# A change to a kernel

A Trainium2 kernel in Tile. Each change is traced through the code before it is run; then its result is given, and at the end why.

## The inputs

From the reference program:

~~~python
D_MODEL = 1024
BATCH = 1
SEQ = 256
DEPTH = 4
CHUNK = 64
N_MIXERS = 3
S5_GROUP = 16
S5_GROUPS = D_MODEL // S5_GROUP
S5_STATE = 64
S5_DT_MIN = 0.001
S5_DT_MAX = 0.1
DA_HEAD_DIM = 64
DA_HEADS = D_MODEL // (2 * DA_HEAD_DIM)
ROPE_THETA = 10000.0
Q_BLOCK = 128
POOL_WINDOWS = (2, 4, 8, 16)
POOL_GROUP = D_MODEL // len(POOL_WINDOWS)
D_FF = 4 * D_MODEL
EPS = 1e-6
N_S5 = (DEPTH + 2) // 3
N_DA = (DEPTH + 1) // 3
N_POOL = DEPTH // 3
kernel_name = 'hybrid_s5_diffattn_pool_stream_encoder'
_drawn_inputs = setup_inputs
def setup_inputs(seed: int = 0) -> dict:
    key = jax.random.key(seed)
    ks = iter(jax.random.split(key, 32))
    f32 = jnp.float32
    def nrm(shape, scale):
        return jax.random.normal(next(ks), shape, f32) * scale
    D, G, P, H = D_MODEL, S5_GROUPS, S5_STATE, S5_GROUP
    x = nrm((BATCH, SEQ, D), 1.0)
    norm_mix = 1.0 + nrm((DEPTH, D), 0.02)
    norm_mlp = 1.0 + nrm((DEPTH, D), 0.02)
    norm_final = 1.0 + nrm((D,), 0.02)
    s5_w_in = nrm((N_S5, D, D), D ** -0.5)
    s5_lam_re = -0.5 + nrm((N_S5, G, P), 0.01)
    s5_lam_im = math.pi * jnp.arange(P, dtype=f32) + nrm((N_S5, G, P), 0.01)
    s5_log_step = jax.random.uniform(next(ks), (N_S5, G), f32, math.log(S5_DT_MIN), math.log(S5_DT_MAX))
    s5_b_re = nrm((N_S5, G, P, H), (2 * H) ** -0.5)
    s5_b_im = nrm((N_S5, G, P, H), (2 * H) ** -0.5)
    s5_c_re = nrm((N_S5, G, H, P), 0.5)
    s5_c_im = nrm((N_S5, G, H, P), 0.5)
    s5_d = nrm((N_S5, D), 1.0)
    s5_w_gate = nrm((N_S5, D, D), D ** -0.5)
    s5_w_out = nrm((N_S5, D, D), D ** -0.5)
    da_w_qkv = nrm((N_DA, D, 3 * D), D ** -0.5)
    da_lam_q1 = nrm((N_DA, DA_HEAD_DIM), 0.1)
    da_lam_k1 = nrm((N_DA, DA_HEAD_DIM), 0.1)
    da_lam_q2 = nrm((N_DA, DA_HEAD_DIM), 0.1)
    da_lam_k2 = nrm((N_DA, DA_HEAD_DIM), 0.1)
    da_subln = 1.0 + nrm((N_DA, 2 * DA_HEAD_DIM), 0.02)
    da_w_o = nrm((N_DA, D, D), D ** -0.5)
    pool_w = nrm((N_POOL, len(POOL_WINDOWS), POOL_GROUP, POOL_GROUP), POOL_GROUP ** -0.5)
    pool_scale = 1.0 + nrm((N_POOL, D), 0.1)
    mlp_w1 = nrm((DEPTH, D, D_FF), D ** -0.5)
    mlp_w2 = nrm((DEPTH, D_FF, D), D_FF ** -0.5)
    return {'x': x, 'norm_mix': norm_mix, 'norm_mlp': norm_mlp, 'norm_final': norm_final,
            's5_w_in': s5_w_in, 's5_lam_re': s5_lam_re, 's5_lam_im': s5_lam_im, 's5_log_step': s5_log_step,
            's5_b_re': s5_b_re, 's5_b_im': s5_b_im, 's5_c_re': s5_c_re, 's5_c_im': s5_c_im, 's5_d': s5_d,
            's5_w_gate': s5_w_gate, 's5_w_out': s5_w_out,
            'da_w_qkv': da_w_qkv, 'da_lam_q1': da_lam_q1, 'da_lam_k1': da_lam_k1, 'da_lam_q2': da_lam_q2,
            'da_lam_k2': da_lam_k2, 'da_subln': da_subln, 'da_w_o': da_w_o,
            'pool_w': pool_w, 'pool_scale': pool_scale, 'mlp_w1': mlp_w1, 'mlp_w2': mlp_w2}
def setup_inputs(seed=0):
    import zlib
    import numpy as np
    out = dict(_drawn_inputs(seed))
    spreads = {}
    factors = {'norm_mix': 3.608, 'norm_final': 2.991, 's5_lam_re': 8.0, 'da_subln': 7.229}
    for name, (base, spread) in spreads.items():
        noise = np.random.default_rng([zlib.crc32(name.encode()), seed]).standard_normal(out[name].shape)
        drawn = base * np.exp(spread * noise) if base else spread * noise
        out[name] = jnp.asarray(drawn.astype(out[name].dtype))
    for name, factor in factors.items():
        out[name] = (out[name] * factor).astype(out[name].dtype)
    return out
~~~

## The kernel

This version passes the check below. Parts that the changes do not touch are left out, as marked.

~~~python
import math
from contextlib import ExitStack
import numpy as np
import concourse.bass as bass
import concourse.tile as tile
from concourse import mybir
F32 = mybir.dt.float32
F32R = mybir.dt.float32r
I32 = mybir.dt.int32
AF = mybir.ActivationFunctionType
ALU = mybir.AluOpType
AX = mybir.AxisListType
D = 1024
NT = 2
EPS = 1e-6
HEADS = 8
NFF = 8
PHASES = [(k, i) for i in range(4) for k in ("mix", "mlp")]
LAM_INIT = 0.8 - 0.6 * math.exp(-0.3 * 1)
POOL_WINDOWS = (2, 4, 8, 16)
NEG = -1e30
def mlp_order():
    o = [("A", 0, 0), ("A", 1, 0), ("A", 0, 1), ("A", 1, 1), ("C", 0, 0), ("C", 0, 1)]
    for c in range(2, NFF):
        o += [("A", c, 0), ("A", c, 1), ("C", c - 1, 0), ("C", c - 1, 1)]
    return o + [("C", NFF - 1, 0), ("C", NFF - 1, 1)]
WEIGHTS = {"g": "s5_w_in", "e": "s5_w_gate", "w": "s5_w_out"}
def plan():
    out = []
    def blocks(name, i, order):
        for n, kh in order:
            for u in range(2):
                out.append((name, i, 512 * kh + 256 * u, 512 * n))
    for phase, i in PHASES:
        if phase == "mlp":
            for kind, c, h in mlp_order():
                blocks(*(("mlp_w1", i, [(c, h)]) if kind == "A" else ("mlp_w2", i, [(h, c)])))
        elif i % 3 == 0:
            j = i // 3
            unit = {}
            for w in SEQ[j].split():
                if w[0] in WEIGHTS:
                    k = unit[w] = unit.get(w, -1) + 1
                    a, b = (512, 256) if w[0] == "g" else (256, 512)
                    out.append((WEIGHTS[w[0]], j, a * k, b * int(w[1])))
        elif i % 3 == 1:
            unit = {}
            for w in SEQ[2].split():
                if w[0] in "gw":
                    k = unit[w] = unit.get(w, -1) + 1
                    out.append(("da_w_qkv" if w[0] == "g" else "da_w_o", 0, 256 * k, 512 * int(w[1])))
        else:
            blocks("pool_w", 0, [(0, 0)])
    return out
M2, M4 = 11, 12
GW = (512, 512)
def whole(name, i, row):
    return name == "s5_w_in" and i == 0 or name == "s5_w_gate" and row < GW[i]
SEQ = {2: "g0 g0 g2 g0 g0 l g2 g2 g2 r00 g1 r20 g1 r01 r21 a01 a00 a10 g1 a11 g3 g3 t00 g1 t01 t10 g3 g3 g4 g4 r10 r30 r31 r11 t11 a02 a13 a03 g4 g4 b00 b01 a12 t03 g5 g5 t13 b11 n00 b10 t02 g5 g5 b03 t12 b13 n10 b02 b12 w0 w1 n01 w1 n11 w0 w0 w0 w1 w1",
       0: "f0 g0 p g2 i0 f1 g1 g0 s0 g1 S0 i1 V0 V1 s1 m0 o1 o0 S1 T0 g2 c0 m1 i2 c1 y0 T1 g3 o2 V2 S2 g3 i3 V3 y1 s2 T2 z0 m2 o3 e0 c2 z1 e1 T3 S3 s3 m3 c3 y2 e1 e0 z2 y3 e0 z3 e1 e0 e1 w0 w0 w0 w1 w0 w1 w1 w1",
       1: "g0 g3 g0 T0 K0 K1 V0 g1 m0 T1 g1 K2 V1 g2 g2 m1 c0 V2 c1 y0 g3 H2 m2 V3 c2 y1 K3 z0 m3 L2 z1 H3 c3 L3 e0 e1 y2 e0 e1 z2 y3 e0 z3 e1 e0 e1 w1 w0 w0 w0 w0 w1 w1 w1"}
class Net:
    def __init__(self, ctx, tc, io):
        self.tc, self.nc, self.io = tc, tc.nc, io
        self.sb = ctx.enter_context(tc.tile_pool(name="sb", bufs=1))
        self.pp = ctx.enter_context(tc.tile_pool(name="pp", bufs=8, space=bass.MemoryType.PSUM))
        self.dram = ctx.enter_context(tc.tile_pool(name="dram", bufs=1, space=bass.MemoryType.DRAM))
        self.y = {}
        self.part = "start"
        self.count = 0
        self.now = 0.0
        self.later = []
        self.seq = 0
        self.plan = plan()
        self.n_units = len(self.plan)
        self.pin = False
        self.loaded, self.split, self.used = [], [], 0
    def t(self, shape, tag, bufs=1, dt=F32):
        self.count += 1
        return self.sb.tile(shape, dt, name=f"{self.part}_{tag}_{self.count}", tag=tag, bufs=bufs)
    def bank(self):
        self.count += 1
        return self.pp.tile([128, 512], F32, name=f"{self.part}_ps_{self.count}", tag="ps")
    def m2(self, shape, dt=F32):
        return self.t(shape, "m2", M2, dt)
    def m4(self, shape, dt=F32):
        return self.t(shape, "m4", M4, dt)
    def defer(self, delay, fn, label=None):
        self.seq += 1
        self.later.append((self.now + delay, self.seq, fn, label))
        self.later.sort(key=lambda v: v[:2])
    def pe(self, us):
        self.now += us
    def poll(self):
        while self.later and self.later[0][0] <= self.now:
            self.later.pop(0)[2]()
    def flush(self, *labels):
        while any(v[3] in labels for v in self.later):
            self.later.pop(0)[2]()
    def mm(self, *a, **k):
        i = self.nc.tensor.matmul(*a, **k)
        if self.pin: self.tc.keep_in_program_order(i)
    def tr(self, *a):
        i = self.nc.tensor.transpose(*a)
        if self.pin: self.tc.keep_in_program_order(i)
    def tt(self, out, a, b, op, eng=None):
        (eng or self.nc.vector).tensor_tensor(out=out, in0=a, in1=b, op=op)
    def ts(self, out, a, s1, op0, s2=None, op1=None, eng=None):
        if op1 is None:
            (eng or self.nc.vector).tensor_scalar(out=out, in0=a, scalar1=s1, scalar2=None, op0=op0)
        else:
            (eng or self.nc.vector).tensor_scalar(out=out, in0=a, scalar1=s1, scalar2=s2, op0=op0, op1=op1)
    def stt(self, out, a, s, b, op0, op1):
        self.nc.vector.scalar_tensor_tensor(out=out, in0=a, scalar=s, in1=b, op0=op0, op1=op1)
    def exp(self, out, x, shape, tag):
        a, n, r, q, u, v, w = (self.t(shape, f"{tag}{k}") for k in range(7))
# ... lines 117 to 133 left out
    RAW, AHEAD = 3, 2
    def load(self):
        raw = self.t([128, 1024], "raw", self.RAW)
        self.nc.sync.dma_start(out=raw, in_=self.io["wts"][len(self.loaded)])
        self.loaded.append(raw)
    def fetch(self):
        nc = self.nc
        while len(self.split) < min(self.used + self.AHEAD, self.n_units):
            while len(self.loaded) < min(len(self.split) + self.RAW, self.n_units):
                self.load()
            raw = self.loaded[len(self.split)]
            if whole(*self.plan[len(self.split)][:3]):
                self.split.append((raw, None))
                continue
            hi = self.t([128, 1024], "whi", self.AHEAD + 1, F32R)
            lo = self.t([128, 1024], "wlo", self.AHEAD + 1, F32R)
            for q in range(2):
                s = slice(512 * q, 512 * q + 512)
                nc.scalar.copy(hi[:, s], raw[:, s])
                self.tt(lo[:, s], raw[:, s], hi[:, s].bitcast(F32), ALU.subtract)
            self.split.append((hi, lo))
    def weights(self):
        self.fetch()
        u = self.split[self.used]
        self.used += 1
        self.fetch()
        return u
    def mm3(self, out, sh, sl, mh, ml, start, stop):
        mm = self.mm
        mm(out, sh, mh, start=start, stop=False, skip_group_check=True)
        mm(out, sh, ml, start=False, stop=False, skip_group_check=True)
        mm(out, sl, mh, start=False, stop=stop, skip_group_check=True)
        self.pe(0.64 * mh.free_size() / 512)
    def gemm_unit(self, xT, u, banks, first, last):
        xh, xl = xT
        hi, lo = self.weights()
        for t in range(NT):
# ... lines 171 to 179 left out
            self.poll()
    def gemm_quarter(self, xT, bank, first, last):
        xh, xl = xT
        hi, lo = self.weights()
        for t in range(NT):
            o = bank[:, 256 * t:256 * t + 256]
            for j in range(4):
                s = slice(256 * j, 256 * j + 256)
                a, b = first and t == 0 and j == 0, last and t == NT - 1 and j == 3
                if lo is None:
                    self.mm(o, xh[:, j, t], hi[:, s], start=a, stop=b, skip_group_check=True)
                    self.pe(0.43)
                else:
                    self.mm3(o, xh[:, j, t], xl[:, j, t], hi[:, s], lo[:, s], start=a, stop=b)
            self.poll()
# ... lines 195 to 211 left out
    def operand(self):
        return tuple(self.m4([128, 4, NT, 128], F32R) for _ in range(2))
    def split_T(self, xT, src, t, scale=None):
        nc = self.nc
        ps = self.bank()
        for q in range(4):
            self.tr(ps[:, 128 * q:128 * q + 128], src[:, 128 * q:128 * q + 128], self.ident)
            self.pe(0.113)
        for q in range(4):
            v = ps[:, 128 * q:128 * q + 128]
            nc.scalar.activation(out=xT[0][:, q, t], in_=v, func=AF.Copy, scale=scale[:, q:q + 1])
            self.stt(xT[1][:, q, t], v, scale[:, q:q + 1], xT[0][:, q, t].bitcast(F32), ALU.mult, ALU.subtract)
# ... lines 224 to 238 left out
    def normed(self, n, t, sub, delay=1.5):
        if n == 0 and t == 0:
            self.xT = [None, None]
        xT = self.xT
        def go():
            if t == 0:
                xT[n] = self.operand()
            self.split_T(xT[n], self.x[t][:, 512 * n:512 * n + 512], t, self.gcol[:, sub, 4 * n:4 * n + 4])
            self.stat(t, n)
        self.defer(delay, go, ("xT", n))
# ... lines 249 to 309 left out
    def cmul(self, outr, outi, ar, ai, br, bi, tmp):
        t1, t2, t3, t4 = tmp
        self.tt(t1, ar, br, ALU.mult)
        self.tt(t2, ai, bi, ALU.mult)
        self.tt(t3, ar, bi, ALU.mult)
        self.tt(t4, ai, br, ALU.mult)
        self.tt(outr, t1, t2, ALU.subtract)
        self.tt(outi, t3, t4, ALU.add)
    def csq(self, outr, outi, r, i, tmp):
        t1, t2 = tmp
        self.tt(t1, r, r, ALU.mult)
        self.tt(t2, i, i, ALU.mult)
        self.stt(outi, r, 2.0, i, ALU.mult, ALU.mult)
        self.tt(outr, t1, t2, ALU.subtract)
    def rounded(self, out, a, s):
        self.ts(out, a, s, ALU.mult, 12582912.0, ALU.add)
        self.ts(out, out, 12582912.0, ALU.subtract)
    def s5_start(self, l):
        self.tables[l] = {} if l else dict(half=0, bc=self.bc)
        yield from self.s5_params(l, self.tables[l])
    def s5_parts(self, l, P, q):
        tb = P[q]
        return [tb["O"], tb["T"], tb["ph"][:, 1:3], tb["rho"]]
    def s5_put(self, l, q):
        P = self.tables[l]
        P["kept", q] = []
        for a in self.s5_parts(l, P, q):
            self.count += 1
            d = self.dram.tile(list(a.shape), F32, name=f"kept_{self.count}")
            self.nc.scalar.dma_start(out=d, in_=a)
            P["kept", q].append(d)
    def s5_get(self, l, q, part):
        P = self.tables[l]
# ... lines 343 to 356 left out
    def s5_params(self, l, P):
        nc = self.nc
        S = [128, 32]
        sm = lambda q: self.t(S, "q_" + q)
        if l:
            p = self.m2([128, 3, 32])
            nc.sync.dma_start(out=p, in_=self.io["s5p"][l])
        else:
            p = self.prm
        lr, dt, mag, r, li = *(sm(q) for q in ("lr", "dt", "mag", "r")), p[:, 1]
        sc = self.t([128, 2, 32], "q_sc")
        pr, pi = (self.t([128, 5, 32], "q_p" + q) for q in "ri")
        nc.vector.memset(pr[:, 4], 1.0)
        nc.vector.memset(pi[:, 4], 0.0)
        self.ts(lr, p[:, 0], -1e-4, ALU.min)
        self.exp(dt, p[:, 2], S, "ex")
# ... lines 373 to 378 left out
        self.rounded(k, th, 1.0 / (2 * math.pi))
        c1 = 6.28125
        c2 = float(np.float32(round((2 * math.pi - c1) * 2 ** 21) / 2 ** 21))
        c3 = 2 * math.pi - c1 - c2
        for q, c in enumerate((c1, c2, c3)):
            self.stt(r, k, -c, r if q else th, ALU.mult, ALU.add)
        a = self.t([128, 2, 32], "q_a")
# ... lines 386 to 394 left out
        self.tt(den, d1, d2, ALU.add)
        nc.vector.reciprocal(out=den, in_=den)
        self.tt(lrd, lr, den, ALU.mult)
        self.tt(lid, li, den, ALU.mult)
# ... lines 399 to 414 left out
        b = [f.unsqueeze(1).broadcast_to([128, 4, 32]) for f in (fr, fi)]
        self.cmul(ch(wa, 0), ch(wa, 1), pr[:, 1:5], pi[:, 1:5], b[0], b[1], [self.m2([128, 4, 32]) for _ in range(4)])
        nc.scalar.mul(wb[:, :, 0], wa[:, :, 1], -1.0)
        nc.scalar.copy(wb[:, :, 1], wa[:, :, 0])
        yield
        self.csq(pr[:, 0], pi[:, 0], pr[:, 2], pi[:, 2], [sm("u0"), sm("u1")])
        nc.scalar.copy(ch(pa, 0), pr[:, 3::-1])
        nc.scalar.mul(ch(pa, 1), pi[:, 3::-1], -1.0)
        nc.scalar.mul(ch(pb, 0), pi[:, 3::-1], -1.0)
# ... lines 424 to 429 left out
        P.update(wa=wa, wb=wb, pa=pa, pb=pb, rho=rho, tau=tau)
    def whole_of(self, g):
        for _ in g:
            pass
    def halves(self, f):
        for g in range(2):
            f(g, slice(64 * g, 64 * g + 64))
    def s5_bc(self, l, P, q):
        if P.get("half") != q // 2:
            P["half"] = q // 2
            bc = self.m4([128, 4, 16, 16])
            self.nc.sync.dma_start(out=bc, in_=self.io["s5bc"][l, q // 2])
            P["bc"] = bc
        jb = slice(8 * (q % 2), 8 * (q % 2) + 8)
        return [P["bc"][:, a, jb] for a in range(4)]
    def products(self, b, wa, wb):
        S = [128, 8, 8, 16]
        tmp = [self.m4(S) for _ in range(2)]
        for o, x, y in zip(tmp, b, (wa, wb)):
            self.tt(o, x.unsqueeze(2).broadcast_to(S), y.rearrange("p j x k -> p j (x k)").unsqueeze(3).broadcast_to(S),
                    ALU.mult)
            yield
        return tmp
    def s5_in_table(self, l, P, q):
        nc = self.nc
        b = self.s5_bc(l, P, q)
        js = slice(8 * q, 8 * q + 8)
        ba = self.ba[q % 2]
        d, e = yield from self.products(b[0:2], P["wa"][:, js], P["wb"][:, js])
        self.tt(d, d, e, ALU.add)
        yield
        if self.swapped(l, q):
            d = d.rearrange("p j (x k) h -> p (j x) k h", x=2)
            self.halves(lambda g, p: nc.scalar.copy(ba[p].rearrange("p j x k g h -> p (j x) k g h")[:, :, 3, g], d[p, :, 3]))
            m = self.m4([128, 2, 32, 16])
            nc.vector.transpose(out=m.rearrange("p i c f -> p f i c"),
                                in_=d.rearrange("p f (i k) h -> p f i (k h)", i=2))
            self.count += 1
            P["swap", q] = self.dram.tile([128, 2, 32, 16], F32, name=f"kept_{self.count}")
            nc.sync.dma_start(out=P["swap", q], in_=m)
        else:
            d = d.rearrange("p j x h -> p (j x) h")
            self.halves(lambda g, p: nc.scalar.copy(ba[p].rearrange("p j x k g h -> p (j x k) g h")[:, :, g], d[p]))
        P[q] = self.s5_late(l, q)
    def swapped(self, l, q):
        return l == 1
    def s5_late(self, l, q, d=None):
        nc = self.nc
        ba, T = self.ba[q % 2], self.T[q % 2]
        js = slice(8 * q, 8 * q + 8)
        tb = dict(d=d, O=self.O[q % 2], T=T)
        def states():
            st = self.st[q % 2]
            for ri in range(2):
                for b in range(2):
                    ps = self.bank()
                    for j in range(4):
                        self.tr(ps[:, 128 * j:128 * j + 128],
                                ba[:, 4 * b + j, ri].rearrange("p k g h -> p (k g h)"), self.ident)
                        self.pe(0.113)
                    nc.scalar.copy(st.rearrange("p m (j x) -> p j m x", x=2)[:, 4 * b:4 * b + 4, :, ri],
                                   ps.rearrange("p (j m) -> p j m", j=4))
        def fetch():
            st = self.st[q % 2]
            kept = self.tables[l]["swap", q].rearrange("(b k h) i c f -> b k h i (c f)", b=4, k=2)
            for k in range(4):
                for g in range(2):
                    r = 32 * k + 16 * g
                    nc.sync.dma_start(out=st[r:r + 16, 64 * g:64 * g + 64].rearrange("p (b c) f -> p b (c f)", b=2),
                                      in_=kept[2 * g:2 * g + 2, k % 2, :, k // 2].rearrange("b h f -> h b f"))
        def outputs():
            d = tb["d"]
            dd = self.t([32, 8, 32], "dd")
            self.tt(dd, self.ident[0:32, 0:32].unsqueeze(1).broadcast_to([32, 8, 32]),
                    self.dsk[:, l, js].unsqueeze(2).broadcast_to([32, 8, 32]), ALU.mult, nc.gpsimd)
            ps = self.bank()
            for j in range(8):
                for ri in range(2):
                    self.mm(ps[0:32, 64 * j:64 * j + 64], ba[:, j, ri, 3].rearrange("p g h -> p (g h)"),
                            d[:, j, ri, 0:4].rearrange("p k h -> p (k h)"), start=ri == 0, stop=ri == 1)
                self.pe(0.22)
            v = ps[0:32].rearrange("p (j x) -> p j x", j=8)
            for g in range(2):
                nc.scalar.activation(out=T[0:32, :, g], in_=v, func=AF.Copy, scale=self.gmask[:, g:g + 1])
            self.tt(T[0:32, :, :, 0:16], T[0:32, :, :, 0:16], dd.rearrange("p j (g h) -> p j g h", g=2), ALU.add)
            for s in range(1, 4):
                nc.scalar.copy(T[32 * s:32 * s + 32, :, :, 16 * s:64], T[0:32, :, :, 0:64 - 16 * s])
        tb.update(S=fetch if self.swapped(l, q) else states, T_=outputs)
        return tb
    def s5_out_table(self, l, P, q):
        nc = self.nc
        c = [P["bc"][:, a, 8 * (q % 2):8 * (q % 2) + 8] for a in (2, 3)]
        js = slice(8 * q, 8 * q + 8)
        O = self.O[q % 2]
        d = self.t([128, 8, 2, 5, 16], "cad", 2)
        nc.scalar.copy(d[:, :, 0, 0], c[0])
        nc.scalar.mul(d[:, :, 1, 0], c[1], -1.0)
        e, f = yield from self.products(c, P["pa"][:, js], P["pb"][:, js])
        e, f = (v.rearrange("p j (x k) h -> p (j x) (k h)", x=2) for v in (e, f))
        self.tt(d.rearrange("p j x k h -> p (j x) (k h)")[:, :, 16:80], e, f, ALU.add)
        for x in range(2):
            yield
            self.halves(lambda g, p: nc.scalar.copy(O[64 * x:64 * x + 64, :, g],
                                                    d[p, :, x, 1:5].rearrange("p j k h -> p j (k h)")))
        P[q]["d"] = d
    def s5_small_tables(self, l, P, q):
        nc = self.nc
        js = slice(8 * q, 8 * q + 8)
        f, n, a = (self.m2([128, 8, 64]) for _ in range(3))
        self.tt(f, self.chunk.unsqueeze(1).broadcast_to([128, 8, 64]),
                P["tau"][:, js].unsqueeze(2).broadcast_to([128, 8, 64]), ALU.mult)
        yield
        self.ts(n, f, 12582912.0, ALU.add, 12582912.0, ALU.subtract)
        self.tt(f, f, n, ALU.subtract)
        nc.scalar.activation(out=a, in_=f, func=AF.Abs)
        yield
        turn = 6.283185
        ph = self.t([128, 3, 8, 64], "ph", 2)
        nc.scalar.activation(out=ph[:, 0], in_=f, func=AF.Sin, scale=-turn)
        nc.scalar.activation(out=ph[:, 1], in_=a, func=AF.Sin, scale=-turn, bias=self.hpi[:, 0:1])
        nc.scalar.activation(out=ph[:, 2], in_=f, func=AF.Sin, scale=turn)
        yield
        rho = self.t([128, 8, 64], "rho", 2)
        nc.scalar.copy(rho, P["rho"][:, js].unsqueeze(2).broadcast_to([128, 8, 64]))
        nc.gpsimd.memset(rho[:, :, 0:1], 0.0)
        P[q].update(ph=ph, rho=rho)
    def s5_state(self, l, P, q, V):
        tb = P[q]
        tb["sb"] = []
        for ri in range(2):
            ps = self.bank()
            for j in range(8):
                self.mm(ps[:, 64 * j:64 * j + 64], self.st[q % 2][:, :, 2 * j + ri], V[:, :, j], start=True, stop=True)
                self.pe(0.213)
            tb["sb"].append(ps.rearrange("p (j c) -> p j c", j=8))
    def s5_chain(self, l, P, q):
        nc = self.nc
        tb = P[q]
        sb = tb["sb"]
        S = [128, 2, 8, 64]
        turn = tb["ph"]
        m = [self.m4(S) for _ in range(2)]
        for a in range(2):
            self.tt(m[a], sb[a].unsqueeze(1).broadcast_to(S), turn[:, a:a + 2], ALU.mult)
        self.tt(m[0], m[0], m[1], ALU.add)
        G = self.m4(S)
        fl = lambda a: a.rearrange("p j c -> p (j c)")
        for a in range(2):
            nc.vector.tensor_tensor_scan(out=fl(G[:, a]), data0=fl(tb["rho"]), data1=fl(m[0][:, a]), initial=0.0,
                                         op0=ALU.mult, op1=ALU.add)
        w = slice(0, 63)
        m = [self.m4(S) for _ in range(2)]
        for a in range(2):
            self.tt(m[a][:, :, :, w], G[:, a, :, w].unsqueeze(1).broadcast_to([128, 2, 8, 63]),
                    turn[:, a:a + 2, :, w], ALU.mult)
        tb["h"] = h = self.m4(S)
        nc.gpsimd.memset(h[:, :, :, 0:1], 0.0)
        for g in range(2):
            for x in range(2):
                p = slice(64 * g, 64 * g + 64)
                self.tt(h[64 * x:64 * x + 64, g, :, 1:64], m[0][p, x, :, w], m[1][p, x, :, w], ALU.add)
    def s5_out(self, l, P, q, V):
        nc = self.nc
        tb = P[q]
        ps = self.bank()
        for j in range(8):
            o = ps[:, 64 * j:64 * j + 64]
            self.mm(o, tb["T"][:, j].rearrange("p g x -> p (g x)"), V[:, :, j], start=True, stop=False,
                    skip_group_check=True)
            for g in range(2):
                self.mm(o[64 * g:64 * g + 64], tb["O"][:, j, g], tb["h"][:, g, j], start=False, stop=g == 1,
                        skip_group_check=True)
            self.pe(0.43)
        Z = self.m2([128, NT, 8, 32])
        nc.scalar.activation(out=Z.rearrange("p t j c -> p j t c"),
                             in_=ps.rearrange("p (j t c) -> p j t c", j=8, t=NT), func=AF.Gelu_apprx_tanh)
        z = self.m2([128, NT, 2, 128])
        for t in range(NT):
            nc.vector.transpose(out=z[:, t].rearrange("p k (j h) -> p j k h", j=8),
                                in_=Z[:, t].rearrange("p j c -> p (j c)"))
        tb["z"] = z
    def s5_z(self, l, P, q, zT, zf):
        nc = self.nc
        z = P[q]["z"]
        pt = self.bank()
        o = pt.rearrange("p (g t a k c) -> p g t a k c", g=2, t=NT, a=2, k=2)
        for t in range(NT):
            for k in range(2):
                self.tr(o[:, :, t, :, k], z[:, t, k], self.ident)
                self.pe(0.113)
        ks = slice(2 * (q % 2), 2 * (q % 2) + 2)
        fl = lambda a: a.rearrange("p k t c -> p (k t c)")
        hf = q // 2
        one = whole("s5_w_gate", l, 512 * hf)
        if q % 2 == 0:
            zf[hf] = self.m4([128, 4, NT, 128])
            zT[hf] = (zf[hf], None) if one else self.operand()
        if not one:
            nc.scalar.copy(fl(zT[hf][0][:, ks]), pt)
            self.tt(fl(zT[hf][1][:, ks]), pt, fl(zT[hf][0][:, ks]).bitcast(F32), ALU.subtract)
        nc.scalar.copy(fl(zf[hf][:, ks]), pt)
    def s5(self, l, done):
        nc = self.nc
        self.pin = True
        V, P = {}, self.tables.get(l)
        zT, zf = [None, None], [None, None]
        sT, gate = [None, None], {}
        win, seen = {}, {}
        def step(c, q):
            P = self.tables.get(l)
            if l and f"{c}{q}" in self.done:
                return
            if c == "p":
                self.whole_of(self.s5_start(l))
            elif c == "f":
                self.first(q)
            elif c == "i":
                self.whole_of(self.s5_in_table(l, P, q))
            elif c == "o":
                self.whole_of(self.s5_out_table(l, P, q))
            elif c == "s":
                self.whole_of(self.s5_small_tables(l, P, q))
            elif c == "S":
                P[q]["S"]()
            elif c == "T":
                P[q]["T_"]()
            elif c in "KHL":
                self.s5_get(l, q, "KHL".index(c))
            elif c == "g":
                k = seen[c, q] = seen.get((c, q), -1) + 1
                self.flush(("xT", k))
                if k == 0:
                    win[q] = self.bank()
                self.gemm_quarter(self.xT[k], win[q], k == 0, k == 1)
            elif c == "V":
                V[q] = self.m2([128, NT, 8, 32])
                u = self.m2([128, 512])
                for t in range(NT):
                    s = slice(256 * t, 256 * t + 256)
                    nc.scalar.activation(out=u[:, s], in_=win[q][:, s], func=AF.Copy, scale=self.rstd[t])
                    nc.vector.transpose(out=V[q][:, t].rearrange("p j c -> p (j c)"), in_=u[:, s])
            elif c == "m":
                self.s5_state(l, P, q, V[q])
            elif c == "c":
                self.s5_chain(l, P, q)
            elif c == "y":
                self.s5_out(l, P, q, V[q])
            elif c == "z":
                self.s5_z(l, P, q, zT, zf)
            elif c == "e":
                n = q
                k = seen[c, n] = seen.get((c, n), -1) + 1
                if k == 0:
                    gate[n] = [self.bank() for _ in range(2)]
                self.gemm_T_unit(zT[k // 2], k % 2, gate[n], k == 0, k == 3)
                if k == 3:
                    sT[n] = self.operand()
                    for b in range(2):
                        sg = self.m2([128, 512])
                        fl = lambda a: a.rearrange("p k t c -> p (k t c)")
                        ks = slice(2 * b, 2 * b + 2)
                        nc.scalar.activation(out=sg, in_=gate[n][b], func=AF.Sigmoid)
                        self.tt(sg, sg, fl(zf[n][:, 2 * b:2 * b + 2]), ALU.mult)
                        nc.scalar.copy(fl(sT[n][0][:, ks]), sg)
                        self.tt(fl(sT[n][1][:, ks]), sg, fl(sT[n][0][:, ks]).bitcast(F32), ALU.subtract)
            elif c == "w":
                k = seen[c, q] = seen.get((c, q), -1) + 1
                if k == 0:
                    win[q] = [self.bank() for _ in range(NT)]
                self.gemm_unit(sT[k // 2], k % 2, win[q], k == 0, k == 3)
                if k == 3:
# ... lines 701 to 704 left out
        for w in SEQ[l].split():
            step(w[0], int(w[1:] or 0))
        self.pin = False
    def attn_rope(self, n, banks):
        self.roped = getattr(self, "roped", {})
        for t in range(NT):
            ps = banks[t].rearrange("p (m a e) -> p m a e", m=8, a=2)
            A, B = self.m2([128, 8, 2, 32]), self.m2([128, 8, 2, 32])
            cb = self.rr[t][:, 0:1].unsqueeze(1).broadcast_to([128, 8, 2, 32])
            sb = self.rr[t][:, 1].unsqueeze(1).broadcast_to([128, 8, 32])
            self.tt(A, ps, cb, ALU.mult)
            self.stt(B[:, :, 0], ps[:, :, 1], -1.0, sb, ALU.mult, ALU.mult)
            self.tt(B[:, :, 1], ps[:, :, 0], sb, ALU.mult)
            self.tt(A, A, B, ALU.add)
            self.roped[n, t] = A
    def attn_turn(self, n, t, qk):
        Af = self.roped[n, t].rearrange("p m a e -> p (m a e)")
        pt = self.bank()
        for h in range(4):
            self.tr(pt[:, 128 * h:128 * h + 128], Af[:, 128 * h:128 * h + 128], self.ident)
            self.pe(0.113)
        key = n // 2, n % 2
        if key not in qk:
            qk[key] = self.m4([128, 4, NT, 128])
        self.nc.scalar.copy(qk[key][:, :, t], pt.rearrange("p (h c) -> p h c", h=4))
    def attn_scores(self, t, h0, st):
        nc = self.nc
        nk = t + 1
        w = 128 * nk
        qT, kT = st["qk"][0, h0 // 4], st["qk"][1, h0 // 4]
        own = slice(128 * t, 128 * t + 128)
        mx, sums = self.t([128, 2, 2], "mx", 4), self.t([128, 2, 2], "sums", 4)
        p = []
        for m in range(2):
            ps = self.bank()
            pv = ps[:, 0:2 * w].rearrange("p (h k) -> p h k", h=2)
            d = slice(64 * m, 64 * m + 64)
            for e in range(2):
                self.mm(pv[:, e], qT[d, h0 % 4 + e, t], kT[d, h0 % 4 + e, 0:nk].rearrange("p t c -> p (t c)"),
                        start=True, stop=True)
                self.pe(0.213 * nk)
            self.tt(pv[:, :, own], pv[:, :, own], st["mask"].unsqueeze(1).broadcast_to([128, 2, 128]), ALU.add)
            nc.vector.tensor_reduce(out=mx[:, m], in_=pv, axis=AX.X, op=ALU.max)
            self.ts(mx[:, m], mx[:, m], -0.125, ALU.mult)
            pm = self.m2([128, 2, w])
            for e in range(2):
                nc.scalar.activation(out=pm[:, e], in_=pv[:, e], func=AF.Exp, bias=mx[:, m, e:e + 1], scale=0.125,
                                     accum_out=sums[:, m, e:e + 1])
            p.append(pm)
        r2, c = self.t([128, 2, 2], "r2", 10), self.t([128, 2], "cc", 4)
        nc.vector.reciprocal(out=r2, in_=sums)
        self.stt(c, sums[:, 0], st["nlam"], r2[:, 1], ALU.mult, ALU.mult)
        a = self.m2([128, 2, w])
        for e in range(2):
            self.stt(a[:, e], p[1][:, e], c[:, e:e + 1], p[0][:, e], ALU.mult, ALU.add)
        st[t, h0] = a, r2
    def attn_swap(self, t, h0, st):
        a, r2 = st[t, h0]
        nk = t + 1
        w = 128 * nk
        pt = self.bank()
        for e in range(2):
            for k in range(nk):
                self.tr(pt[:, w * e + 128 * k:w * e + 128 * k + 128], a[:, e, 128 * k:128 * k + 128], self.ident)
                self.pe(0.113)
        aT = self.m2([128, 2, nk, 128])
        self.nc.scalar.copy(aT.rearrange("p e k c -> p (e k c)"), pt[:, 0:2 * w])
        st[t, h0] = aT, r2
    def attn_product(self, t, h0, st):
        nc = self.nc
        aT, r2 = st[t, h0]
        nk = t + 1
        v = st["v"]
        po = self.bank()
        for e in range(2):
# ... lines 780 to 789 left out
        e0 = h0 % 4
# ... lines 791 to 801 left out
    def attn(self, done):
# ... lines 803 to 812 left out
        st = dict(qk=qk, v=v, mask=mask, nlam=nlam, o={})
        oT = [None, None]
        def unit(key, xT, need):
            k = seen[key] = seen.get(key, -1) + 1
            self.flush((need, k // 2))
            if k == 0:
                win[key] = [self.bank() for _ in range(NT)]
            self.gemm_unit(xT[k // 2], k % 2, win[key], k == 0, k == 3)
            return k == 3
        def step(c, a, b):
            if c == "l":
                self.tt(lp, lq[:, 0:2], lq[:, 2:4], ALU.mult)
                nc.vector.tensor_reduce(out=ls, in_=lp, axis=AX.X, op=ALU.add)
                self.exp(le, ls, [128, 2], "el")
                self.tt(nlam, le[:, 1:2], le[:, 0:1], ALU.subtract)
                self.ts(nlam, nlam, -LAM_INIT, ALU.add)
            elif c == "g":
                if unit(("g", a), self.xT, "xT"):
                    if len(qk) == 0 and "rr" not in st:
                        st["rr"] = True
                        for t in range(NT):
                            self.ts(self.rr[t], rope[:, t], self.rstd[t], ALU.mult)
                    if a < 4:
                        self.attn_rope(a, win["g", a])
                    else:
                        for t in range(NT):
                            if v[t] is None:
                                v[t] = self.m4([128, D])
                            nc.scalar.activation(out=v[t][:, 512 * (a - 4):512 * (a - 4) + 512], in_=win["g", a][t],
                                                 func=AF.Copy, scale=self.rstd[t])
            elif c == "r":
                self.attn_turn(a, b, qk)
            elif c == "a":
                self.attn_scores(a, 2 * b, st)
            elif c == "t":
                self.attn_swap(a, 2 * b, st)
            elif c == "b":
                self.attn_product(a, 2 * b, st)
            elif c == "n":
                if oT[b] is None:
                    oT[b] = self.operand()
                self.split_T(oT[b], st["o"][a, b].rearrange("p h e -> p (h e)"), a, self.subln)
            elif c == "w":
                if unit(("w", a), oT, "oT"):
                    for t in range(NT):
                        xs = self.x[t][:, 512 * a:512 * a + 512]
                        self.tt(xs, win["w", a][t], xs, ALU.add)
                        done(a, t)
        self.pin = True
        for w in SEQ[2].split():
            step(w[0], int(w[1:2] or 0), int(w[2:3] or 0))
        self.pin = False
    def pool(self, sub, done):
        nc = self.nc
        scale = self.m4([128, D])
        nc.scalar.dma_start(out=scale, in_=self.io["pscale"])
        pT = [self.operand() for _ in range(2)]
        g = self.gcol[:, sub]
        bands, banks = [], []
        for w in range(2):
            b = self.m4([128, 2, 384])
            nc.scalar.dma_start(out=b, in_=self.io["band"][:, 2 * w:2 * w + 2])
            bands += [b[:, 0], b[:, 1]]
        for t in range(NT):
            for w in range(4):
                b = bands[w][:, 0:256] if t == 0 else bands[w][:, 256:384]
                self.ts(b, b, self.rstd[t], ALU.mult)
                if t == 0:
                    banks.append(self.bank())
                for j in range(2):
                    c = slice(256 * w + 128 * j, 256 * w + 128 * j + 128)
                    o = banks[w][:, 256 * j:256 * j + 256]
                    self.mm(o if t == 0 else o[:, 128:256], self.x[t][:, c], b, start=t == 0 and j == 0,
                            stop=t == 1 and j == 1, skip_group_check=True)
                    self.pe(0.43 - 0.21 * t)
        for w in range(4):
            for j in range(2):
# ... lines 890 to 894 left out
        for u in range(2):
            hi, lo = self.weights()
            banks = [self.bank() for _ in range(NT)]
            for t in range(NT):
                for gg in range(2):
# ... lines 900 to 905 left out
            for t in range(NT):
                y = self.m2([128, 512])
                cs = slice(512 * u, 512 * u + 512)
                self.tt(y, banks[t], scale[:, cs], ALU.mult)
                self.tt(self.x[t][:, cs], self.x[t][:, cs], y, ALU.add)
                done(u, t)
    def build(self):
        nc, io = self.nc, self.io
        self.x = [self.t([128, D], f"x{t}") for t in range(NT)]
        xv = io["x"].rearrange("(t c s) d -> t s c d", t=NT, s=4)
        self.ident = self.t([128, 128], "ident")
        cols = self.t([128, 9, 8], "gcol")
        self.prm = self.t([128, 3, 32], "prm", 1)
        nc.scalar.dma_start(out=self.ident, in_=io["ident"])
        nc.scalar.dma_start(out=cols, in_=io["cols"])
        for n in range(2):
            for t in range(NT):
                if (n, t) == (0, 0):
                    nc.sync.dma_start(out=self.prm, in_=io["s5p"][0])
                nc.sync.dma_start(out=self.x[t][:, 512 * n:512 * n + 512], in_=xv[t, :, :, 512 * n:512 * n + 512])
            self.load()
            if n == 0:
                self.bc = self.m4([128, 4, 16, 16])
                nc.sync.dma_start(out=self.bc, in_=io["s5bc"][0, 0])
        self.gcol = cols
        self.dsk, self.chunk = self.t([32, 2, 32], "dsk"), self.t([128, 64], "chunk")
        self.gmask = self.t([32, 2], "gmask")
        nc.sync.dma_start(out=self.dsk, in_=io["dskip"])
        nc.sync.dma_start(out=self.chunk, in_=io["chunk"])
        nc.sync.dma_start(out=self.gmask, in_=io["gmask"])
        self.mhalf, self.hpi = self.t([128, 1], "mhalf"), self.t([128, 1], "hpi")
        nc.gpsimd.memset(self.mhalf, -0.5)
        nc.gpsimd.memset(self.hpi, math.pi / 2)
        nc.scalar.activation(out=self.t([128, 1], "warm"), in_=self.mhalf, func=AF.Sin)
        self.ba = [self.t([128, 8, 2, 4, 2, 16], f"ba{b}") for b in range(2)]
        self.st = [self.t([128, 128, 16], f"st{b}") for b in range(2)]
        self.O = [self.t([128, 8, 2, 64], f"O{b}") for b in range(2)]
        self.T = [self.t([128, 8, 2, 64], f"T{b}") for b in range(2)]
        for a in (self.ba[0], self.T[0], self.ba[1], self.T[1]):
            nc.gpsimd.memset(a, 0.0)
        self.subln = self.t([128, 4], "subln")
        self.ts(self.subln, cols[:, 8, 0:4], 1.0 - LAM_INIT, ALU.mult, eng=nc.gpsimd)
        self.ss, self.rstd, self.rstd2 = ([None, None] for _ in range(3))
        self.xT = [None, None]
        self.tables = {}
        self.done = set()
        for phase, i in PHASES:
            self.part = f"{phase}{i}"
            if phase == "mix":
                after = lambda n, t, s=2 * i + 1: self.normed(n, t, s)
                if i % 3 == 0:
                    self.s5(i // 3, after)
                elif i % 3 == 1:
                    self.attn(after)
                else:
                    self.pool(2 * i, after)
                continue
            if i < 2:
                self.pump(self.s5_ahead(i == 0), 5.0, 3.0)
            if i == 2:
                self.tables[1][0]["T_"]()
                self.done.add("T0")
            if i == 1:
                nxt = lambda n, t: self.stat(t, n)
            elif i < 3:
                nxt = lambda n, t, s=2 * i + 2: self.normed(n, t, s)
            else:
                gf = self.m4([128, D])
                nc.scalar.dma_start(out=gf, in_=io["gfin"])
                nxt = lambda n, t: self.last(gf, n, t)
            self.mlp(i, nxt)
            self.flush("tables")
        while self.later:
            self.later.pop(0)[2]()
    def s5_ahead(self, a):
        P = self.tables
# ... lines 982 to 995 left out
    def pump(self, g, first, step):
        def go():
            try:
                next(g)
            except StopIteration:
                return
            self.defer(step, go, "tables")
        self.defer(first, go, "tables")
    def last(self, gf, n, t):
        nc = self.nc
        cs = slice(512 * n, 512 * n + 512)
        y = self.m2([128, 512])
        self.stat(t, n)
        self.tt(y, self.x[t][:, cs], gf[:, cs], ALU.mult)
# ... lines 1010 to 1013 left out
        for n in range(2):
# ... lines 1015 to 1017 left out
            else:
                nc.scalar.activation(out=y, in_=y, func=AF.Copy, scale=self.rstd[t])
            nc.sync.dma_start(out=ov[t, :, :, 512 * n:512 * n + 512], in_=y)
def token_of_row():
    p = np.arange(128)
    return np.stack([128 * t + 4 * (p % 32) + p // 32 for t in range(NT)])
def constants():
# ... lines 1025 to 1034 left out
        for col, (tk, to) in enumerate(((0, 0), (0, 1), (1, 1))):
# ... lines 1036 to 1039 left out
    chunk = np.broadcast_to(np.arange(64, dtype=f) - 32, (128, 64))
    return dict(ident=np.eye(128, dtype=f), rope=rope, mask=mask, band=band, chunk=chunk, gmask=gmask)
def lay_out(inp):
    a = {}
# ... lines 1044 to 1064 left out
    g[8] = np.tile(inp["da_subln"][0], 8)
# ... lines 1066 to 1079 left out
def program(nc, arrays):
    io = {k: nc.dram_tensor(f"in_{k}", v.shape, F32, kind="ExternalInput").ap() for k, v in arrays.items()}
    io["out"] = nc.dram_tensor("out_y", (256, 1024), F32, kind="ExternalOutput").ap()
    with tile.TileContext(nc) as tc, ExitStack() as ctx:
        Net(ctx, tc, io).build()
def kernel(**inputs):
    import concourse.bacc as _bacc
    from concourse.bass_utils import run_bass_kernel_spmd as _run
    arrays = lay_out({k: np.asarray(v) for k, v in inputs.items()})
    nc = _bacc.Bacc("TRN2", target_bir_lowering=False, num_devices=1)
    program(nc, arrays)
    r = _run(nc, [{f"in_{k}": v for k, v in arrays.items()}], core_ids=[0])
    return r.results[0]["out_y"].reshape(1, 256, 1024)
~~~

## The check

Each version is built for the chip and then run in the instruction-level simulator with its race detector on. The run must end, and the outputs must be finite and agree with the reference within bounds. A version can fail by a data race, a semaphore race, a deadlock, NaN or inf, wrong values, a read of memory that it has not written, or a refusal by the build. The simulator fills memory that was never written with NaN and refuses most reads of bytes that still belong to an earlier tile. Tile gives a tile its slot at its first write; tiles of one tag take their slots in the order in which the code first writes them, while other ready work may be reordered; a deadlock over slots is found when the kernel is built.

## Change 1, to the kernel above

~~~diff
--- before.py
+++ after.py
@@ -57,8 +57,8 @@
 def whole(name, i, row):
     return name == "s5_w_in" and i == 0 or name == "s5_w_gate" and row < GW[i]
 SEQ = {2: "g0 g0 g2 g0 g0 l g2 g2 g2 r00 g1 r20 g1 r01 r21 a01 a00 a10 g1 a11 g3 g3 t00 g1 t01 t10 g3 g3 g4 g4 r10 r30 r31 r11 t11 a02 a13 a03 g4 g4 b00 b01 a12 t03 g5 g5 t13 b11 n00 b10 t02 g5 g5 b03 t12 b13 n10 b02 b12 w0 w1 n01 w1 n11 w0 w0 w0 w1 w1",
-       0: "f0 g0 p g2 i0 f1 g1 g0 s0 g1 S0 i1 V0 V1 s1 m0 o1 o0 S1 T0 g2 c0 m1 i2 c1 y0 T1 g3 o2 V2 S2 g3 i3 V3 y1 s2 T2 z0 m2 o3 e0 c2 z1 e1 T3 S3 s3 m3 c3 y2 e1 e0 z2 y3 e0 z3 e1 e0 e1 w0 w0 w0 w1 w0 w1 w1 w1",
-       1: "g0 g3 g0 T0 K0 K1 V0 g1 m0 T1 g1 K2 V1 g2 g2 m1 c0 V2 c1 y0 g3 H2 m2 V3 c2 y1 K3 z0 m3 L2 z1 H3 c3 L3 e0 e1 y2 e0 e1 z2 y3 e0 z3 e1 e0 e1 w1 w0 w0 w0 w0 w1 w1 w1"}
+       0: "f0 g0 p g2 i0 f1 g1 g0 s0 g1 S0 i1 V0 V1 s1 m0 o1 o0 S1 n0 T0 m1 c0 g2 n1 i2 c1 y0 T1 g3 o2 V2 S2 g3 i3 V3 y1 s2 T2 m2 z0 o3 e0 n2 c2 z1 e1 T3 S3 s3 m3 e1 n3 c3 y2 e0 z2 y3 e0 z3 e1 e0 e1 w0 w0 w0 w1 w0 w1 w1 w1",
+       1: "g0 g3 g0 T0 K0 K1 V0 g1 m0 T1 g1 n0 K2 V1 g2 m1 c0 g2 n1 V2 c1 y0 g3 H2 m2 V3 y1 n2 K3 c2 z0 m3 L2 z1 H3 e0 n3 c3 L3 e1 y2 e0 e1 z2 y3 e0 z3 e1 e0 e1 w1 w0 w0 w0 w0 w1 w1 w1"}
 class Net:
     def __init__(self, ctx, tc, io):
         self.tc, self.nc, self.io = tc, tc.nc, io
@@ -461,11 +461,11 @@
         if self.swapped(l, q):
             d = d.rearrange("p j (x k) h -> p (j x) k h", x=2)
             self.halves(lambda g, p: nc.scalar.copy(ba[p].rearrange("p j x k g h -> p (j x) k g h")[:, :, 3, g], d[p, :, 3]))
-            m = self.m4([128, 2, 32, 16])
-            nc.vector.transpose(out=m.rearrange("p i c f -> p f i c"),
+            m = self.m4([128, 2, 16, 32])
+            nc.vector.transpose(out=m.rearrange("p i f c -> p f i c"),
                                 in_=d.rearrange("p f (i k) h -> p f i (k h)", i=2))
             self.count += 1
-            P["swap", q] = self.dram.tile([128, 2, 32, 16], F32, name=f"kept_{self.count}")
+            P["swap", q] = self.dram.tile([128, 2, 16, 32], F32, name=f"kept_{self.count}")
             nc.sync.dma_start(out=P["swap", q], in_=m)
         else:
             d = d.rearrange("p j x h -> p (j x) h")
@@ -487,15 +487,15 @@
                         self.tr(ps[:, 128 * j:128 * j + 128],
                                 ba[:, 4 * b + j, ri].rearrange("p k g h -> p (k g h)"), self.ident)
                         self.pe(0.113)
-                    nc.scalar.copy(st.rearrange("p m (j x) -> p j m x", x=2)[:, 4 * b:4 * b + 4, :, ri],
-                                   ps.rearrange("p (j m) -> p j m", j=4))
+                    nc.scalar.copy(st.rearrange("p a (j x) c -> p j x a c", x=2)[:, 4 * b:4 * b + 4, ri],
+                                   ps.rearrange("p (j a c) -> p j a c", j=4, a=4))
         def fetch():
             st = self.st[q % 2]
-            kept = self.tables[l]["swap", q].rearrange("(b k h) i c f -> b k h i (c f)", b=4, k=2)
+            kept = self.tables[l]["swap", q].rearrange("(b k h) i f c -> b k h i (f c)", b=4, k=2)
             for k in range(4):
                 for g in range(2):
                     r = 32 * k + 16 * g
-                    nc.sync.dma_start(out=st[r:r + 16, 64 * g:64 * g + 64].rearrange("p (b c) f -> p b (c f)", b=2),
+                    nc.sync.dma_start(out=st[r:r + 16, 2 * g:2 * g + 2].rearrange("p b f c -> p b (f c)"),
                                       in_=kept[2 * g:2 * g + 2, k % 2, :, k // 2].rearrange("b h f -> h b f"))
         def outputs():
             d = tb["d"]
@@ -554,13 +554,25 @@
         nc.gpsimd.memset(rho[:, :, 0:1], 0.0)
         P[q].update(ph=ph, rho=rho)
     def s5_state(self, l, P, q, V):
+        P[q]["rows"] = S = self.m4([128, 4, 4, 2, 32])
+        for b in range(2):
+            ps = self.bank()
+            for i in range(2):
+                for r in range(2):
+                    j = 4 * b + 2 * i + r
+                    self.mm(ps[64 * r:64 * r + 64, 256 * i:256 * i + 256], V[:, :, j],
+                            self.st[q % 2][:, :, 2 * j:2 * j + 2].rearrange("p a x c -> p a (x c)"),
+                            start=True, stop=True, skip_group_check=True)
+                self.pe(0.43)
+            self.nc.scalar.copy(S[:, 2 * b:2 * b + 2].rearrange("p i a x c -> p (i a x c)"), ps)
+    def s5_turn(self, l, P, q):
         tb = P[q]
         tb["sb"] = []
         for ri in range(2):
             ps = self.bank()
-            for j in range(8):
-                self.mm(ps[:, 64 * j:64 * j + 64], self.st[q % 2][:, :, 2 * j + ri], V[:, :, j], start=True, stop=True)
-                self.pe(0.213)
+            for i in range(4):
+                self.tr(ps[:, 128 * i:128 * i + 128], tb["rows"][:, i, :, ri], self.ident)
+                self.pe(0.113)
             tb["sb"].append(ps.rearrange("p (j c) -> p j c", j=8))
     def s5_chain(self, l, P, q):
         nc = self.nc
@@ -670,6 +682,8 @@
                     nc.vector.transpose(out=V[q][:, t].rearrange("p j c -> p (j c)"), in_=u[:, s])
             elif c == "m":
                 self.s5_state(l, P, q, V[q])
+            elif c == "n":
+                self.s5_turn(l, P, q)
             elif c == "c":
                 self.s5_chain(l, P, q)
             elif c == "y":
@@ -938,7 +952,7 @@
         nc.gpsimd.memset(self.hpi, math.pi / 2)
         nc.scalar.activation(out=self.t([128, 1], "warm"), in_=self.mhalf, func=AF.Sin)
         self.ba = [self.t([128, 8, 2, 4, 2, 16], f"ba{b}") for b in range(2)]
-        self.st = [self.t([128, 128, 16], f"st{b}") for b in range(2)]
+        self.st = [self.t([128, 4, 16, 32], f"st{b}") for b in range(2)]
         self.O = [self.t([128, 8, 2, 64], f"O{b}") for b in range(2)]
         self.T = [self.t([128, 8, 2, 64], f"T{b}") for b in range(2)]
         for a in (self.ba[0], self.T[0], self.ba[1], self.T[1]):
~~~

### Trace

1. The diff, hunk by hunk.
- SEQ: new words `n0..n3` in orders 0 and 1; some `g`, `m`, `c`, `z`, `e`, `y` words move.
- `s5_in_table`: `m` (tag m4) and the DRAM `swap` tile become `[128,2,16,32]`; the VectorE transpose writes `p i f c`.
- `states`: the ScalarE copy writes `st` as `p a (j x) c`.
- `fetch`: new source and destination patterns.
- `s5_state`: operands swapped, two banks, new m4 tile `rows`; the new `s5_turn` takes two more banks and transposes.
- `step`: dispatch of `n`.
- `build`: `st` becomes `[128,4,16,32]`, still 8 KiB.

2. Layout of `st`, layer 0. Old: `st[p, m, 2j+ri]`. New: `st[p, a, 2j+x, c]` with m = 32a+c. `ps` column is 128j+m = `(j a c)` with j=4, a=4, c=32. Destination `[:, 4b:4b+4, ri]` has shape `[128,4,4,32]`, equal to the source. The loops over ri and b cover all 16 f.

3. Layer 1. The transpose output is iterated `p f i c` before and after, so only the storage order changes: `m[p,i,f,c]`. Old destination: m = 64g+32b+c, order `(c f)`. New: `st[r:r+16, 2g:2g+2]`, a = 2g+b, order `(f c)`, source `kept` also `(f c)`, 512 contiguous elements. For k=3, g=1: rows 112..127, a=2,3, `kept[2:4,1,:,1]`. Same mapping. The off-diagonal blocks (a outside 2g..2g+1) must be zero; no memset covers `st`, they come from layer 0's `states`, which transposes the memset `ba`. In both layouts those blocks are m outside 64g..64g+63, so layer 0 writes those zeros at the bytes layer 1 reads. Whether `s5_get` or `s5_ahead` touch `st` is left out.

4. `s5_state` values. Old: `sb[m, j, ch] = sum_p st[p,m,2j+ri] V[p,ch,j]`, with ch = (t, last index of `V[:, :, j]`), 64 wide. New: `V[:, :, j]` is stationary, M=64; the moving operand is `(a, x c)`, N=256. Output `ps[64r+ch, 256i + 64a+32x+c]`. b=0,i=0,r=0: j=0, partitions 0..63, columns 0..255. b=0,i=1,r=1: j=3, partitions 64..127, columns 256..511. b=1,i=1,r=1: j=7. The bank is fully written. Each matmul has `start=True, stop=True`; the Trainium skill, "PSUM — Partial Sum Buffer", states that the start flag clears bits, not data, so the earlier halves survive. Both operands begin at partition 0, and the output start 64 is a legal column tile.

5. `rows[:, 2b+i, a, x, c]`, with I=2b+i and j=2I+r. `s5_turn` transposes `rows[:, I, :, ri]`, a `[128,4,32]` pattern with steps 64 and 1, giving `ps[32a+c, 128I+64r+ch]` = `ps[m, 64j+ch]`. This equals the old `sb`. Is a strided transpose input legal? The Trainium skill does not say; the pattern has partition dim 0 and two element steps inside the row, the same form as `z[:, t, k]` in `s5_z`. This stays a small open risk.

6. Data order in SEQ 0: `m0 n0 c0`, `m1 n1 c1`, `m2 n2 c2`, `m3 n3 c3` hold; `S_q` and `V_q` precede `m_q`; `S2` follows `m0`, `S3` follows `m1`. `T0` follows `o0`; `y0` follows `c0`, `T0`. `g2` second trip precedes `V2`. SEQ 1: the same chains hold; `K2` after `m0`, `K3` after `m1`. `H2` follows `y0`. `H3` follows `y1` and `c1`; `L2` follows `y0`. `c2` follows `H2`, `c3` follows `H3`, as before. `e0`, first trip, now precedes `c3` but follows `z1`, which completes `zT[0]`. `plan()` reads the same SEQ, so the weight order follows.

7. PSUM, 8 slots, and Tile picks any free slot; `pin` holds TensorE in program order. A deadlock needs eight banks whose release lies behind later TensorE work. SEQ 0: `g0,g2,g1` open three `win` banks; `V0 V1` free two. `win2` lives to `V2`. `n0` 2 banks until `c0`; `T0` 1, `m1` 2 transient: peak 6. `n1` 2, `y0`, `T1`, `win3`: at most 1+2+1+1+1. Late: `e0`, `e1` hold 4 from `e1`; `n2` 2 until `c2`, which needs no TensorE; `z1`, `T3`, `S3` (4) and `m3` are each freed by a ScalarE copy. `n3` 2, then `y2`. Persistent 4 plus `sb` 2 leaves two rotating banks. SEQ 1: `win3` held from the start, `win1`, `win2`, `sb` 2, `m1` 2: below 8. No cycle here.

8. Tag m4, 12 slots, is the tight resource: `rows` adds one tile from `m_q` to `n_q`. SEQ 0 early: `xT` holds 2 (one tile per half, each until its last `g`), `bc` 1. `rows0` lives across `o1 o0 S1`: products take 2 each, transient; 2+1+1+2 = 6. At `c0`: 2, `rows1`, chain tiles m,m,G,m,m,h. The first pair is released after the scan, so the peak is G,m,m,h = 4: total 7. `n1` frees `rows1`. `i2`: new `bc`, 2 products, `h0` held; old `bc` is free after `o0`. `c1`: 2+1+h0+4 = 8.

9. SEQ 0 late. The last `g3` frees `xT`. `m2 z0`: `rows2`, `zf0`, `zT0`; `whole("s5_w_gate", l, 0)` is true, so half 0 has no operand pair. `o3`: bc+rows2+zf0+2 = 5. `c2`: zf0+4. `c3`: zf0, h2, +4, `rows3` freed by `n3`. `z2`: zf1 and a pair. Far below 12.

10. SEQ 1: `xT` 4. What `s5_get` allocates is left out. `c0`, after the first `g2`, the last reader of `xT[0]`: 2+rows1+4 = 7; before the change, 6. `c1`: 2+h0+4 = 7, unchanged. `m2` comes after the last `g3`, so `xT` is gone. Anything kept in m4 by `s5_get` would need six slots to block `c0`.

11. Tag m2, 11 slots: SEQ 0 moves no `V`, `y`, `s` word across another, and `z0` crosses only `m2`. In SEQ 1 `y1` moves ahead of `c2`, freeing `V1` sooner. `rows` is 4·4·2·32·4 = 4096 bytes, the existing m4 size; SBUF use is unchanged.

12. Engine neighbours. The new ScalarE copies read a bank after four matmuls and write fp32 SBUF; Tile orders them by tile access. The matmuls at r=0 and r=1 are column tiles on one row tile, in different quadrants. In SEQ 1, `T0` is skipped through `self.done`; `n0` is not in that set by any printed line.

13. Weighing. The index mapping reproduces the old `sb` exactly, slot counts stay within 8 banks and 12 m4 slots, and every read has a writer. The riskiest new access is `tb["rows"][:, i, :, ri]` as a strided transpose input, whose bytes are fully written by the copy `S[:, 2 * b:2 * b + 2]` for b=0,1. Remaining risks are a builder refusal of that pattern and an m4 shortage through the omitted `s5_get`. The forecast is a pass.

Verdict before the run: it passes the check (chance of passing: 77 in 100).

### Result

The version was refused by the build.

~~~text
AssertionError: matmul: the stationary operand (lhsT) lowers to [[512, 128], [256, 2], [1, 32]], which must be a [K, M] pattern with exactly one free dimension (got 3 dims including the partition dim); slice or rearrange lhsT so its free dims merge (the compiler back end: "RHS AP can only have one free dimension")
  line 720, in s5: step(w[0], int(w[1:] or 0))
  line 684, in step: self.s5_state(l, P, q, V[q])
  line 563, in s5_state: self.mm(ps[64 * r:64 * r + 64, 256 * i:256 * i + 256], V[:, :, j],
  line 101, in mm: i = self.nc.tensor.matmul(*a, **k)
~~~

## Trying a fix

The build refuses the first matmul of `s5_state`. `V[q]` is `[128, NT, 8, 32]`, so `V[:, :, j]` lowers to t step 256, count 2, and c step 1, count 32. These do not merge, and a stationary operand may have one free dimension. The change set this off by moving `V[:, :, j]` from moving to stationary. A repair can put t beside c: `V` stored as `[128, 8, NT, 32]`, with its writer and its reader in `s5_out` following. `s5_turn` repeats the slip: a transpose computes `in.T @ identity`, so `tb["rows"][:, i, :, ri]`, steps 64 and 1, is likely stationary too. Storing x before a makes that slice 128 contiguous elements. Ordering `rows` at its ScalarE copy keeps the new `st` layout and the contiguous DMA runs.

~~~diff
--- before.py
+++ after.py
@@ -555,5 +555,5 @@
         P[q].update(ph=ph, rho=rho)
     def s5_state(self, l, P, q, V):
-        P[q]["rows"] = S = self.m4([128, 4, 4, 2, 32])
+        P[q]["rows"] = S = self.m4([128, 4, 2, 4, 32])
         for b in range(2):
             ps = self.bank()
@@ -561,9 +561,11 @@
                 for r in range(2):
                     j = 4 * b + 2 * i + r
-                    self.mm(ps[64 * r:64 * r + 64, 256 * i:256 * i + 256], V[:, :, j],
+                    self.mm(ps[64 * r:64 * r + 64, 256 * i:256 * i + 256], V[:, j].rearrange("p t c -> p (t c)"),
                             self.st[q % 2][:, :, 2 * j:2 * j + 2].rearrange("p a x c -> p a (x c)"),
                             start=True, stop=True, skip_group_check=True)
                 self.pe(0.43)
-            self.nc.scalar.copy(S[:, 2 * b:2 * b + 2].rearrange("p i a x c -> p (i a x c)"), ps)
+            v = ps.rearrange("p (i a x c) -> p i x a c", i=2, a=4, x=2)
+            for x in range(2):
+                self.nc.scalar.copy(S[:, 2 * b:2 * b + 2, x], v[:, :, x])
     def s5_turn(self, l, P, q):
         tb = P[q]
@@ -572,5 +574,5 @@
             ps = self.bank()
             for i in range(4):
-                self.tr(ps[:, 128 * i:128 * i + 128], tb["rows"][:, i, :, ri], self.ident)
+                self.tr(ps[:, 128 * i:128 * i + 128], tb["rows"][:, i, ri].rearrange("p a c -> p (a c)"), self.ident)
                 self.pe(0.113)
             tb["sb"].append(ps.rearrange("p (j c) -> p j c", j=8))
@@ -607,5 +609,5 @@
         for j in range(8):
             o = ps[:, 64 * j:64 * j + 64]
-            self.mm(o, tb["T"][:, j].rearrange("p g x -> p (g x)"), V[:, :, j], start=True, stop=False,
+            self.mm(o, tb["T"][:, j].rearrange("p g x -> p (g x)"), V[:, j].rearrange("p t c -> p (t c)"), start=True, stop=False,
                     skip_group_check=True)
             for g in range(2):
@@ -675,10 +677,10 @@
                 self.gemm_quarter(self.xT[k], win[q], k == 0, k == 1)
             elif c == "V":
-                V[q] = self.m2([128, NT, 8, 32])
+                V[q] = self.m2([128, 8, NT, 32])
                 u = self.m2([128, 512])
                 for t in range(NT):
                     s = slice(256 * t, 256 * t + 256)
                     nc.scalar.activation(out=u[:, s], in_=win[q][:, s], func=AF.Copy, scale=self.rstd[t])
-                    nc.vector.transpose(out=V[q][:, t].rearrange("p j c -> p (j c)"), in_=u[:, s])
+                    nc.vector.transpose(out=V[q][:, :, t], in_=u[:, s].rearrange("p (j c) -> p j c", j=8))
             elif c == "m":
                 self.s5_state(l, P, q, V[q])
~~~

Both stationary operands become single runs, 64 elements of `V` and 128 of `rows`, with the same values in the same order. Tile sizes and slot counts stay as they were. The VectorE transpose now writes blocks of 32 at step 64, as strided outputs elsewhere already do, and each bank gets two copies with three free dimensions. The new word order was never built, so a hidden slot deadlock over PSUM or m4 is the main remaining risk; a pass is likelier. Chance of passing: 77 in 100.

The patched version passed the check.

The run confirms that the patched lines build and compute right values under the check; it was not run on a chip. The patch cures the refusal: `V[:, j]` is one run, and the operand swap and the `st` layout stay. It gives up the single evacuating copy of each bank in `s5_state`, now two. The `rows` reordering was not tested alone, so its need stays unproven. Reordering the moving operand is another place for that mend.

## Why change 1 failed

The message gives the rule: a matmul's stationary operand must have exactly one free dimension after its mergeable dims are merged. In the passing kernel `V[:, :, j]` stood third, as the moving operand, in `s5_state` and `s5_out`. In `s5_state` the stationary operand was `self.st[q % 2][:, :, 2 * j + ri]`, one free dim of step 16 and count 128, so it met the rule without being flattened.

On a chip. The build refuses this version, so no program exists and nothing reaches a chip.

The trace in hindsight. Step 4 is true in "`V[:, :, j]` is stationary, M=64", but it stopped short there. It checked the start partitions and never asked whether a slice legal as the moving operand is legal as the stationary one. The passing code hints at the rule by flattening its stationary slices, as in `ba[:, j, ri, 3].rearrange("p g h -> p (g h)")`.

Step 5 is false in "the same form as `z[:, t, k]`": `z` is `[128, NT, 2, 128]`, so that slice has one contiguous free dim, while `tb["rows"][:, i, :, ri]` has two. The Trainium skill, "TensorE: Matmul & The Clock Gate", writes a transpose as the input transposed times identity, so the same refusal was likely next; no run tried it. The patched version lacks it: `tb["rows"][:, i, ri]` is 128 contiguous elements. Step 13 is wrong in forecasting a pass, and its list of remaining risks leaves out the stationary `V[:, :, j]`, which the build refused.

To carry over. When a change swaps the operands of a matmul or feeds a new slice to a TensorE transpose, write out step and count for each dim of the slice that becomes stationary and check that its free dims merge into one. A slice accepted as the moving operand proves nothing for that position.
